# A change to a kernel

A Trainium2 kernel in Tile for eight cores. Each change is traced through the code before it is run; then its result is given, and at the end why.

## The inputs

From the reference program:

~~~python
D_MODEL = 1024
BATCH = 1
SEQ = 512
DEPTH = 2
CHUNK = 64
N_MIXERS = 2
RWKV_HEAD = 64
RWKV_HEADS = D_MODEL // RWKV_HEAD
DECAY_LORA = 64
AAA_LORA = 64
MV_LORA = 32
GATE_LORA = 160
GN_EPS = 64e-5
CONV_WIDTH = 31
FFN_CONV_WIDTH = 3
D_FF = 2816
MEM_TOKENS = 256
XATTN_HEADS = 4
XATTN_HEAD_DIM = D_MODEL // XATTN_HEADS
NORM_EPS = 1e-6
LN_EPS = 1e-5
kernel_name = 'hybrid_rwkv7_conformer_memxattn_trunk'
~~~

The reference program's inputs, by name, type and shape, before any split over the cores:

~~~text
x: bfloat16 [1, 512, 1024]
mem: bfloat16 [1, 256, 1024]
mem_norm_g: bfloat16 [1024]
norm_mix_g: bfloat16 [2, 1024]
norm_xattn_g: bfloat16 [2, 1024]
norm_ffn_g: bfloat16 [2, 1024]
final_norm_g: bfloat16 [1024]
rwkv_mu: bfloat16 [1, 6, 1024]
rwkv_w_r: bfloat16 [1, 1024, 1024]
rwkv_w_k: bfloat16 [1, 1024, 1024]
rwkv_w_v: bfloat16 [1, 1024, 1024]
rwkv_w_o: bfloat16 [1, 1024, 1024]
rwkv_w0: bfloat16 [1, 1024]
rwkv_w1: bfloat16 [1, 1024, 64]
rwkv_w2: bfloat16 [1, 64, 1024]
rwkv_a0: bfloat16 [1, 1024]
rwkv_a1: bfloat16 [1, 1024, 64]
rwkv_a2: bfloat16 [1, 64, 1024]
rwkv_g1: bfloat16 [1, 1024, 160]
rwkv_g2: bfloat16 [1, 160, 1024]
rwkv_k_k: bfloat16 [1, 1024]
rwkv_k_a: bfloat16 [1, 1024]
rwkv_r_k: bfloat16 [1, 16, 64]
rwkv_ln_g: bfloat16 [1, 1024]
rwkv_ln_b: bfloat16 [1, 1024]
rwkv_v0: bfloat16 [0, 1024]
rwkv_v1: bfloat16 [0, 1024, 32]
rwkv_v2: bfloat16 [0, 32, 1024]
conv_w_in: bfloat16 [1, 1024, 2048]
conv_b_in: bfloat16 [1, 2048]
conv_dw: bfloat16 [1, 31, 1024]
conv_dw_b: bfloat16 [1, 1024]
conv_ln_g: bfloat16 [1, 1024]
conv_ln_b: bfloat16 [1, 1024]
conv_w_out: bfloat16 [1, 1024, 1024]
conv_b_out: bfloat16 [1, 1024]
xattn_w_q: bfloat16 [2, 1024, 1024]
xattn_w_kv: bfloat16 [2, 1024, 2048]
xattn_w_o: bfloat16 [2, 1024, 1024]
ffn_w_in: bfloat16 [2, 1024, 5632]
ffn_dw: bfloat16 [2, 3, 5632]
ffn_w_out: bfloat16 [2, 2816, 1024]
~~~

## The kernel

This version passes the check below. Parts that the changes do not touch are left out, as marked.

~~~python
from contextlib import ExitStack
import numpy as np
import ml_dtypes
import concourse.bass as bass
from concourse import mybir
F32 = mybir.dt.float32
BF = mybir.dt.bfloat16
HF = mybir.dt.float16
FR = mybir.dt.float32r
A = mybir.AluOpType
AF = mybir.ActivationFunctionType
AX = mybir.AxisListType
C8 = ("core_a", "core_b", "hbm")
C4 = ("core_a", "core_b")
G8 = [list(range(8))]
EC = float(np.exp(-0.5))
def input_shard_spec():
    return {
        "mem": (None, "hbm", None),
        "rwkv_w_r": (None, None, C8),
        "rwkv_w_k": (None, None, C8),
        "rwkv_w_v": (None, None, C8),
# ... lines 23 to 37 left out
def _const_table():
# ... lines 39 to 48 left out
    for l in range(6):
        i = p[:, None]
        k = p[None, :]
        lv.append(((i >> (l + 1)) == (k >> (l + 1))) & (((i >> l) & 1) == 1) & (((k >> l) & 1) == 0))
    lv = np.concatenate([x.astype(np.float64) for x in lv], 1)
    lv0t = (lv[:, 0:128]).T
# ... lines 55 to 57 left out
def kernel(tc, ins, outs):
    nc = tc.nc
    out = outs[0]
    V, S, P, T = nc.vector, nc.scalar, nc.gpsimd, nc.tensor
# ... lines 62 to 64 left out
    ET = mybir.EngineType
    ms_ctx = tc.manual_schedule(engines={ET.Activation, ET.SP, ET.PE, ET.DVE, ET.Pool})
    ctab = nc.inline_tensor(_const_table(), name="ctab")
    NCT = 128 * 5 + 512 + 768 + 128 + 64
    with (
        tc.tile_pool(name="cst", bufs=1) as cp,
        tc.tile_pool(name="big", bufs=3) as bigp,
        tc.tile_pool(name="wrk", bufs=1) as wp,
# ... lines 73 to 76 left out
    ):
        S.preload_act_table_set("natural_log_exp_and_others")
        def dep(inst, prev):
            tc.add_manual_dep(inst.ins, prev.ins.name,
                              mybir.DependencyInfo(mybir.DependencyClass.Sync, mybir.DependencyReason.DATA), reason="gate")
        kp_ = st_l.enter_context(tc.tile_pool(name="wkv", bufs=1))
        ap_ = st_r.enter_context(tc.tile_pool(name="pha", bufs=1, side="right"))
        def ps(nm):
            return pp.tile([128, 512], F32, tag="b", name=nm)
        def psb(nm, dt=HF):
            return pp.tile([128, 1024], dt, tag="b", name=nm)
        def ag(dst, src, pat, kw="repeat"):
            with tc.collective(replica_groups=G8, shared_outs=[dst], sems=1) as cc:
                (recv,) = cc.sems
                inc = cc.remote_dma_broadcast_einops(dst, src, remote_sem=recv, **{kw: pat})
                cc.wait_inc(recv, inc, acquire=[dst])
        def bc(ap, n):
            return ap.unsqueeze(len(ap.shape)).broadcast_to(list(ap.shape) + [n])
        sd = nc.sync.dma_start
        xt = ap_.tile([128, 4, 1024], BF, name="xt")
        xsrc = ins["x"][0].rearrange("(b p) d -> b p d", p=128)
        sd(out=xt[:, 0], in_=xsrc[0])
        CT = cp.tile([128, NCT], BF, name="CT")
# ... lines 100 to 103 left out
        BO = CT[:, 128:256]
        CENT = CT[:, 256:384]
        BOM = CT[:, 384:512]
        ONESD = CT[:, 512:640]
        MA = CT[:, 640:1152]
        LV = [CT[:, 1152 + 128 * l:1152 + 128 * (l + 1)] for l in range(6)]
        LV0T = CT[:, 1920:2048]
        I64 = CT[:, 2048:2112]
        gv = cp.tile([128, 2, 13, 4], BF, name="gv")
# ... lines 113 to 116 left out
        wk0 = ap_.tile([128, 2, 4, 128], BF, name="wk0")
        wr0 = ap_.tile([128, 2, 4, 128], BF, name="wr0")
        wv0 = ap_.tile([128, 2, 4, 128], BF, name="wv0")
        w1w = ap_.tile([128, 2, 4, 64], BF, name="w1w")
        w1a = ap_.tile([128, 2, 4, 64], BF, name="w1a")
        w1g = ap_.tile([128, 2, 4, 160], BF, name="w1g")
        def ldw(t, n):
            sd(out=t[:].rearrange("p a j c -> p a (j c)"), in_=ins[n][0].rearrange("(a p j) c -> p a (j c)", a=2, p=128))
        rows = ap_.tile([48, 128], BF, name="rows")
        V.memset(rows[:], 0.0)
        wag2 = ap_.tile([128, 3, 128], BF, name="wag2")
# ... lines 128 to 145 left out
        def load_xw(l, pool):
            wq = pool.tile([128, 8, 256], BF, tag="wq", name="wq")
            wk = pool.tile([128, 8, 256], BF, tag="wk", name="wk")
            wv = pool.tile([128, 8, 256], BF, tag="wv", name="wv")
            wo = pool.tile([128, 2, 1024], BF, name="wo")
            h256 = (pid // 2) * 256
            def ld_q():
                for a in range(2):
                    yield sd(out=wq[:, a * 4:a * 4 + 4], in_=ins["xattn_w_q"][l, a * 512:a * 512 + 512].rearrange("(p j) e -> p j e", p=128))
            def ld_kv(t, o_):
                for a in range(2):
                    yield sd(out=t[:, a * 4:a * 4 + 4],
                             in_=ins["xattn_w_kv"][l][a * 512:a * 512 + 512, bass.ds(h256 + o_, 256)].rearrange("(p j) e -> p j e", p=128))
            def ld_o():
                yield sd(out=wo[:], in_=ins["xattn_w_o"][l].rearrange("(c p) d -> p c d", p=128))
            return (wq, wk, wv, wo), (ld_q, lambda: ld_kv(wk, 0), lambda: ld_kv(wv, 1024), ld_o)
        def run_ld(fns, gate=None):
            for fn in fns:
                for d_ in fn():
                    if gate is not None:
                        dep(d_, gate)
        def load_win(l, gate=None):
            win = rp.tile([128, 8, 2, 352], BF, tag="win", name="win")
            for a in range(2):
                for g in range(2):
                    d_ = sd(out=win[:, a * 4:a * 4 + 4, g, :],
                            in_=ins["ffn_w_in"][l][a * 512:a * 512 + 512, bass.ds(pid * 352 + (1 - g) * 2816, 352)].rearrange("(p j) c -> p j c", p=128))
                    if gate is not None:
                        dep(d_, gate)
            return win
        def load_wout(l, mbs, gate=None, qs=(0, 1, 2, 3), t=None):
            ts = []
            src = ins["ffn_w_out"][l].rearrange("(r q) d -> q r d", r=8)
            for mb in mbs:
                n = min(128, 352 - mb * 128)
                if t is None or len(mbs) > 1:
                    t = rp.tile([128, 8, 1024], BF, tag=f"wout{mb}", name=f"wout{mb}")
                for q in qs:
                    d_ = sd(out=t[0:n, 2 * q:2 * q + 2], in_=src[mb * 128:mb * 128 + n, 2 * q:2 * q + 2])
                    if gate is not None:
                        dep(d_, gate)
                ts.append(t)
            return ts
        wrm = cp.tile([128, 512], BF, name="wrm")
        V.memset(wrm[:], 0.0)
        def warm(n, cols=512):
            pw_ = ps("warm")
            for _ in range(n):
                T.matmul(pw_[:, 0:cols], wrm[:, 0:128], wrm[:, 0:cols], start=True, stop=True)
        warm(10)
        eps6 = cp.tile([128, 1], F32, name="eps6")
        V.memset(eps6[:], 1e-6)
        epsgn = cp.tile([128, 1], F32, name="epsgn")
        V.memset(epsgn[:], 64e-5)
        eps5 = cp.tile([128, 1], F32, name="eps5")
        V.memset(eps5[:], 1e-5)
        b10 = cp.tile([128, 1], F32, name="b10")
        V.memset(b10[:], float(10.0 * np.log(2.0)))
        mhalf = cp.tile([128, 4], F32, name="mhalf")
        V.memset(mhalf[:], -0.5)
        one1 = cp.tile([1, 64], BF, name="one1")
        V.memset(one1[:], 1.0)
        hT = ap_.tile([128, 8, 513], HF, name="hT")
        V.memset(hT[:, :, 0:1], 0.0)
        lpay = ap_.tile([128, 3, 64], HF, name="lpay")
        V.memset(lpay[:, 2, :], 0.0)
        scm = kp_.tile([128, 8, 64], BF, name="scm")
        V.memset(scm[:], 1.0)
        V.memset(scm[:, :, 0:1], 0.0)
        PP = kp_.tile([128, 8, 65], F32, name="PP")
        V.memset(PP[:, :, 0:1], 1.0)
        MB = kp_.tile([128, 8, 128], HF, name="MB")
        V.memset(MB[:, 0:2, :], 0.0)
        BZt = kp_.tile([128, 4, 2, 2, 64], HF, name="BZt")
        KZt = kp_.tile([128, 4, 2, 2, 64], HF, name="KZt")
        GT = kp_.tile([128, 8, 2, 64], HF, name="GT")
        HH = kp_.tile([128, 8, 2, 64], F32, name="HH")
        for t in (BZt, KZt, GT, HH):
            P.memset(t[:], 0.0)
        idh = cp.tile([128, 128], HF, name="idh")
        idf = cp.tile([128, 128], F32, name="idf")
        PM = cp.tile([128, 2, 64], F32, name="PM")
        ssA = wp.tile([128, 4], F32, name="ssA")
        rsA = wp.tile([128, 4], F32, name="rsA")
        junk = wp.tile([128, 1024], BF, name="junk")
        junk2 = ap_.tile([128, 1024], BF, tag="t2k", name="junk2")
        def sq_act(b):
            S.activation(junk[:], xt[:, b], AF.Square, accum_out=ssA[:, b:b + 1])
        def sq_dve(b):
            V.scalar_tensor_tensor(junk2[:], xt[:, b], 1.0, xt[:, b], A.mult, A.mult, accum_out=ssA[:, b:b + 1])
        def rsq(b):
            S.activation(rsA[:, b:b + 1], ssA[:, b:b + 1], AF.Ln, bias=eps6[:], scale=1.0 / 1024.0)
            S.activation(rsA[:, b:b + 1], rsA[:, b:b + 1], AF.Exp, scale=-0.5)
        def scl(b):
            V.tensor_scalar(xt[:, b].bitcast(HF), xt[:, b], rsA[:, b:b + 1], None, A.mult)
        def tpo(b):
            hb = xt[:, b].bitcast(HF).rearrange("p (a f j) -> p a f j", a=2, j=4)
            tp = psb(f"tpA{b}")
            for a in range(2):
                for j in range(4):
                    kc = a * 4 + j
                    T.transpose(tp[:, kc * 128:kc * 128 + 128], hb[:, a, :, j], idh[:])
            return tp
        def evA(b, tp, cpy):
            cpy(hT[:, :, 1 + b * 128:1 + b * 128 + 128], tp[:].rearrange("p (k t) -> p k t", k=8))
# ... lines 251 to 273 left out
        gf = cp.tile([128, 2, 13, 4], F32, name="gf")
        gmu = ap_.tile([128, 2, 6, 4], F32, name="gmu")
        gm1 = ap_.tile([128, 2, 6, 4], F32, name="gm1")
# ... lines 277 to 282 left out
        for nm, t, mi_ in (("k", wk0, 2), ("r", wr0, 0)):
            prv = ap_.tile([128, 8, 128], HF, name=f"wp_{nm}")
# ... lines 285 to 290 left out
        evA(3, tp3, V.tensor_copy)
        xw0, xl0 = load_xw(0, ap_)
        sd(out=wag2[0:64, 0, :], in_=ins["rwkv_w2"][0])
        sd(out=wag2[64:128, 0, :], in_=ins["rwkv_a2"][0])
# ... lines 295 to 299 left out
        def proj(nm, mid=None):
            p_ = ps(f"pj_{nm}")
            cur, prv = wsc[nm]
            for kc in range(8):
                T.matmul(p_[:], prv[:, kc, :], hT[:, kc, 0:512], start=kc == 0, stop=False)
            for kc in range(8):
                if kc == (2 if nm == "r" else 4) and mid:
                    mid()
                T.matmul(p_[:], cur[:, kc, :], hT[:, kc, 1:513], start=False, stop=kc == 7)
            return p_
        own = ap_.tile([128, 8, 65], HF, name="own")
        V.tensor_copy(own[:], hT[:, :, bass.ds(pid * 64, 65)])
        xx = ap_.tile([128, 8, 64], HF, name="xx")
        V.tensor_tensor(xx[:], own[:, :, 0:64], own[:, :, 1:65], A.subtract)
        og = ap_.tile([128, 8, 64], HF, name="og")
        mix = {nm: ap_.tile([128, 8, 64], HF, name=f"mx_{nm}") for nm in "wag"}
        for kc in range(8):
            S.activation(og[:, kc], own[:, kc, 1:65], AF.Copy, scale=gf[:, kc // 4, 0, kc % 4:kc % 4 + 1])
        for kc in range(4):
            S.activation(mix["a"][:, kc], xx[:, kc], AF.Copy, scale=gmu[:, 0, 4, kc:kc + 1])
        for nm, i, parts in (("w", 1, (0, 1)), ("g", 5, (0, 1)), ("a", 4, (1,))):
            for a in parts:
                V.tensor_tensor(mix[nm][:, a * 4:a * 4 + 4], xx[:, a * 4:a * 4 + 4], bc(gmu[:, a, i, :], 64), A.mult)
        for nm in "wga":
# ... lines 324 to 327 left out
        pv = cp.tile([128, 48], F32, name="pv")
        V.tensor_copy(pv[:], pv_ps[:, 0:48])
        w0h = cp.tile([128, 4], F32, name="w0h")
# ... lines 331 to 337 left out
        ka1 = cp.tile([128, 1], F32, name="ka1")
# ... lines 339 to 341 left out
        for kc in range(8):
            T.matmul(l1a[0:64, 0:64], w1w[:, kc // 4, kc % 4, :], mix["w"][:, kc, :], start=kc == 0, stop=kc == 7)
        for kc in range(8):
            T.matmul(l1a[64:128, 0:64], w1a[:, kc // 4, kc % 4, :], mix["a"][:, kc, :], start=kc == 0, stop=kc == 7)
        for kc in range(8):
            T.matmul(l1g[:, 0:64], w1g[:, kc // 4, kc % 4, 0:128], mix["g"][:, kc, :], start=kc == 0, stop=kc == 7)
        for kc in range(8):
            l1i = T.matmul(l1g[0:32, 64:128], w1g[:, kc // 4, kc % 4, 128:160], mix["g"][:, kc, :], start=kc == 0, stop=kc == 7)
        sqk = kp_.tile([128, 512], BF, tag="s1", name="sqk")
        S.activation(sqk[:], pk[:], AF.Square, scale=w0h[:, 2:3])
        kkn = kp_.tile([128, 512], F32, tag="f1", name="kkn")
# ... lines 353 to 355 left out
        tg = ap_.tile([128, 2, 64], F32, name="tg")
# ... lines 357 to 359 left out
        rk_ = kp_.tile([128, 512], F32, tag="f2", name="rk_")
# ... lines 361 to 364 left out
        lall = ap_.tile([128, 8, 3, 64], HF, name="lall")
        prv = ap_.tile([128, 8, 128], HF, name="wp_v")
        with tc.collective(replica_groups=G8, shared_outs=[lall[:]], sems=1) as cc:
            inc = cc.remote_dma_broadcast_einops(lall[:], lpay[:], remote_sem=cc.sems[0], repeat="R p c f -> S p R c f")
            for a in range(2):
                P.tensor_tensor(prv[:, a * 4:a * 4 + 4], wv0[:, a], bc(gmu[:, a, 3, :], 128), A.mult)
            cc.wait_inc(cc.sems[0], inc, acquire=[lall[:]])
        ssm = wp.tile([128, 2], F32, name="ssm")
        V.scalar_tensor_tensor(junk[:], memt, 1.0, memt, A.mult, A.mult, accum_out=ssm[:, 0:1])
        wsc["v"] = (wv0[:].bitcast(HF).rearrange("p a j c -> p (a j) c"), prv)
        S.preload_act_table_set("natural_log_exp_and_others")
        S.activation(rk_[:], rk_[:], AF.Ln, scale=float(2.0 ** 20))
        S.activation(rk_[:], rk_[:], AF.Exp, scale=-0.5, bias=b10[:])
        an = kp_.tile([128, 512], HF, name="an")
        V.tensor_tensor(an[:], kkn[:], rk_[:], A.mult)
        for a in range(2):
            V.tensor_tensor(wv0[:, a].bitcast(HF), wv0[:, a], bc(gm1[:, a, 3, :], 128), A.mult)
        S.preload_act_table_set("exp_and_others")
        k_bf = kp_.tile([128, 512], HF, tag="s4", name="k_bf")
        V.tensor_scalar(ssm[:, 1:2], ssm[:, 0:1], 1.0 / 1024.0, 1e-6, A.mult, A.add)
        mb_ = ap_.tile([128, 2, 128, 4], HF, tag="t2k", name="mb_")
        mbf = mb_[:].rearrange("p a f j -> p (a f j)")
        aktmp = [kp_.tile([128, 2, 2, 128], F32, tag="aktmp", bufs=2, name="aktmp")[:] for _ in range(2)]
        for a in range(2):
            P.tensor_tensor(aktmp[a].rearrange("p c q t -> p (c q t)"), memt[:, a * 512:a * 512 + 512], gmem[:, a * 512:a * 512 + 512], A.mult)
        zw = ps("zw")
        za = ps("za")
        zwi = []
        def zwa():
            zwi.append(T.matmul(zw[:], wag2[0:64, 0, :], lall[0:64, :, 1, :], start=True, stop=True))
            T.matmul(za[:], wag2[64:128, 0, :], lall[64:128, :, 1, :], start=True, stop=True)
        pr = proj("r", zwa)
        r_bf = kp_.tile([128, 512], HF, name="r_bf")
        sd(out=wag2[:, 1, :], in_=ins["rwkv_g2"][0, 0:128])
        sd(out=wag2[0:32, 2, :], in_=ins["rwkv_g2"][0, 128:160])
        run_ld(xl0, zwi[0])
        for a in range(2):
            sd(out=gv[:, a, 2:4], in_=ins["norm_xattn_g"][:, a * 512:a * 512 + 512].rearrange("l (p j) -> p l j", p=128))
        xown = cp.tile([128, 512], BF, name="xown")
        for a in range(2):
            sd(out=xown[a * 64:a * 64 + 64, :], in_=ins["x"][0][bass.ds(pid * 64, 64), a * 512:a * 512 + 512])
        w_o = bigp.tile([128, 8, 1024], BF, tag="big", name="w_o")
        for q in range(4):
            sd(out=w_o[:, 2 * q:2 * q + 2], in_=ins["rwkv_w_o"][0].rearrange("(r p) d -> p r d", p=128)[:, 2 * q:2 * q + 2])
        gown = cp.tile([128, 4, 512], BF, name="gown")
        for i, g_ in enumerate((ins["norm_ffn_g"][0], ins["norm_mix_g"][1], ins["norm_ffn_g"][1], ins["final_norm_g"])):
            for a in range(2):
                sd(out=gown[a * 64:a * 64 + 64, i, :], in_=g_[a * 512:a * 512 + 512].partition_broadcast(64))
        fdr = wp.tile([12, 352], BF, name="fdr")
        for l in range(2):
            for g in range(2):
                sd(out=fdr[l * 6 + g * 3:l * 6 + g * 3 + 3, :],
                   in_=ins["ffn_dw"][l][:, bass.ds(pid * 352 + g * 2816, 352)])
        lgb = cp.tile([128, 2, 8], BF, name="lgb")
        sd(out=lgb[:, 0], in_=ins["conv_ln_g"][0].rearrange("(r p) -> p r", p=128))
        sd(out=lgb[:, 1], in_=ins["conv_ln_b"][0].rearrange("(r p) -> p r", p=128))
        tw = kp_.tile([128, 512], F32, tag="f1", name="tw")
        S.activation(tw[:], zw[:], AF.Tanh, bias=w0h[:, 0:1], scale=0.5)
        ta = kp_.tile([128, 512], HF, tag="s5", name="ta")
        S.activation(ta[:], za[:], AF.Tanh, bias=w0h[:, 1:2], scale=0.5)
        S.copy(k_bf[:], pk[:])
        S.copy(r_bf[:], pr[:])
        V.tensor_scalar(tw[:], tw[:], -0.5 * EC, -0.5 * EC, A.mult, A.add)
        L = kp_.tile([128, 512], F32, tag="f2", name="L")
        hv = [slice(0, 256), slice(256, 512)]
        for e in hv:
            V.tensor_tensor_scan(L[:, e], scm[:].rearrange("p c t -> p (c t)")[:, e], tw[:, e], 0.0, A.mult, A.add)
        c3 = lambda ap: ap.rearrange("p (c t) -> p c t", c=8)
        Pinv = kp_.tile([128, 512], F32, name="Pinv")
        for e in range(2):
            S.activation(PP[:, 4 * e:4 * e + 4, 1:65], c3(L[:])[:, 4 * e:4 * e + 4], AF.Exp)
        S.activation(Pinv[:], L[:], AF.Exp, scale=-1.0)
        PC = PP[:, :, 64:65]
        fac = kp_.tile([128, 512], HF, tag="s1", name="fac")
        P.tensor_scalar(fac[:], ta[:], w0h[:, 3:4], ka1[:], A.mult, A.add)
        P.tensor_tensor(ssm[:, 0:1], ssm[:, 1:2], mhalf[:, 0:1], A.pow)
        an_a = kp_.tile([128, 512], HF, tag="s3", name="an_a")
        V.tensor_scalar(an_a[:], ta[:], -0.5, -0.5, A.mult, A.add)
        bvec = kp_.tile([128, 512], HF, tag="s2", name="bvec")
        V.tensor_tensor(bvec[:], an[:], an_a[:], A.mult)
        kp = kp_.tile([128, 512], HF, tag="kp", name="kp")
        bt = kp_.tile([128, 512], FR, name="bt")
        kt = kp_.tile([128, 512], FR, name="kt")
        AR = kp_.tile([128, 4, 2, 128], FR, name="AR")
        q4 = lambda ap: ap.rearrange("p (c q) t -> p c q t", c=4)
        arv = lambda i: AR[:, :, i, :].rearrange("p c (q t) -> p c q t", q=2)
        cv = [slice(0, 2), slice(2, 4)]
        for e in cv:
            P.tensor_tensor(arv(1)[:, e], q4(c3(r_bf[:]))[:, e], q4(PP[:, :, 1:65])[:, e], A.mult)
        for a in range(2):
            S.activation(mbf[:, a * 512:a * 512 + 512], aktmp[a].rearrange("p c q t -> p (c q t)"), AF.Copy, scale=ssm[:, 0:1])
        V.tensor_tensor(arv(0), q4(c3(an[:])), q4(PP[:, :, 0:64]), A.mult)
        for e in hv:
            V.tensor_tensor(bt[:, e], bvec[:, e], Pinv[:, e], A.mult)
        V.tensor_tensor(kp[:], k_bf[:], fac[:], A.mult)
        P.tensor_tensor(kt[:], kp[:], Pinv[:], A.mult)
        v_bf = kp_.tile([128, 512], HF, name="v_bf")
        bh = kp_.tile([128, 512], HF, tag="s5", name="bh")
        kh = kp_.tile([128, 512], HF, name="kh")
        rkp = kp_.tile([128, 512], HF, name="rkp")
        dPC = kp_.tile([128, 8, 64], HF, name="dPC")
        g_bf = kp_.tile([128, 512], HF, name="g_bf")
        def xpre_q(l, xw, copy=True):
            wq = xw[0]
            wqT = wp.tile([128, 2, 8, 128], BF, name="wqT")
            fs = []
            for ec in range(2):
                tq = psb(f"tq{l}{ec}", BF)
                for kc in range(8):
                    T.transpose(tq[:, kc * 128:kc * 128 + 128], wq[:, kc, ec * 128:ec * 128 + 128], ident)
                fs.append(lambda ec=ec, tq=tq: S.copy(wqT[:, ec].rearrange("p k t -> p (k t)"), tq[:]))
                if copy:
                    fs[-1]()
            return wqT if copy else (wqT, fs)
        def xpre_kv(l, xw, parts=((0, 0), (0, 1), (1, 0), (1, 1)), pkv=None):
            if pkv is None:
                pkv = ps(f"pkv{l}")
            for i, ec in parts:
                for kc in range(8):
                    T.matmul(pkv[:, (2 * i + ec) * 128:(2 * i + ec) * 128 + 128], xw[1 + i][:, kc, ec * 128:ec * 128 + 128],
                             memT[:, kc, :], start=kc == 0, stop=kc == 7)
            if (1, 1) not in parts:
                return pkv
            kvT = wp.tile([128, 4, 128], HF, name="kvT")
            S.copy(kvT[:].rearrange("p c m -> p (c m)"), pkv[:])
            return kvT
        def xpre_a(l, wqT, kvT, parts=(0, 1), Ao=None, dve=False):
            if Ao is None:
                Ao = wp.tile([128, 8, 128], HF, name="Ao")
            for a in parts:
                pA = ps(f"pA{l}{a}")
                for j in range(4):
                    kc = a * 4 + j
                    for ec in range(2):
                        T.matmul(pA[:, j * 128:j * 128 + 128], wqT[:, ec, kc, :], kvT[:, ec, :], start=ec == 0, stop=ec == 1)
                if dve:
                    V.tensor_tensor(Ao[:, a * 4:a * 4 + 4], pA[:].rearrange("p (j m) -> p j m", j=4), bc(gx[:, a, l, :], 128), A.mult)
                    continue
                for j in range(4):
                    S.activation(Ao[:, a * 4 + j], pA[:, j * 128:j * 128 + 128], AF.Copy, scale=gx[:, a, l, j:j + 1])
            return Ao
        def xpre_b(l, xw, kvT):
            wo = xw[3]
            Bo = wp.tile([128, 1024], HF, name="Bo")
            for a in range(2):
                pB = ps(f"pB{l}{a}")
                for ec in range(2):
                    T.matmul(pB[:], kvT[:, 2 + ec, :], wo[:, ec, a * 512:a * 512 + 512], start=ec == 0, stop=ec == 1)
                S.copy(Bo[:, a * 512:a * 512 + 512], pB[:])
            return Bo
        AB = kp_.tile([128, 2, 4, 2, 128], HF, name="AB")
        AK = kp_.tile([128, 2, 4, 2, 128], HF, name="AK")
        AZt = kp_.tile([128, 4, 2, 2, 64], HF, name="AZt")
        Vt = kp_.tile([128, 4, 2, 64], HF, name="Vt")
        m4 = MA.rearrange("p (c a t) -> p c a t", c=2, a=2)
        def amat_mm(g, src):
            pb2 = [ps(f"a{g}{h}") for h in range(2)]
            for c in (2 * g, 2 * g + 1):
                for h in range(2):
                    hs = slice(h * 64, h * 64 + 64)
                    T.matmul(pb2[h][:, (c % 2) * 256:(c % 2) * 256 + 256], src[hs, c * 128:c * 128 + 128],
                             AR[hs, c].rearrange("p a t -> p (a t)"), start=True, stop=True)
            return [p_[:].rearrange("p (c a t) -> p c a t", c=2, a=2) for p_ in pb2]
        aktmp += [w_[:, 4 * b:4 * b + 4].bitcast(F32).rearrange("p k e -> p (k e)").rearrange("p (c a t) -> p c a t", c=2, a=2)
                  for w_ in xw0[0:2] for b in range(2)]
        def amat_k(g):
            p4 = amat_mm(g, kt)
            for h in range(2):
                t_ = aktmp[2 + 2 * g + h]
                S.copy(t_, p4[h])
                P.tensor_tensor(AK[:, h, 2 * g:2 * g + 2], t_, m4, A.mult)
        pab, pnm = [], []
        def b_products():
            pab.extend(amat_mm(g, bt) for g in range(2))
            pnm.extend(ps(f"pnm{h}") for h in range(2))
            for h in range(2):
                hs = slice(h * 64, h * 64 + 64)
                for c in range(4):
                    T.matmul(pnm[h][:, c * 128:c * 128 + 128], AR[hs, c, 0, :], bt[hs, c * 128:c * 128 + 128], start=True, stop=True)
        pvv = proj("v", b_products)
        TT = [kp_.tile([128, 4, 128], HF, name=f"TT{g}") for g in range(2)]
        mb4 = lambda m: m.unsqueeze(1).broadcast_to([128, 4, 128])
        abt = aktmp[0:2]
        for h in range(2):
            for g in range(2):
                V.tensor_tensor(AB[:, h, 2 * g:2 * g + 2, 0, :], pab[g][h][:, :, 0, :], m4[:, :, 0, :], A.mult)
            for g in range(2):
                S.copy(abt[g][:, h], pab[g][h][:, :, 1, :])
            V.tensor_tensor(TT[h][:], pnm[h][:].rearrange("p (i t) -> p i t", i=4), mb4(LV[0]), A.mult)
            V.tensor_tensor(TT[h][:], TT[h][:], mb4(ident), A.add)
        S.copy(v_bf[:], pvv[:])
        t1 = ps("t1")
        for c in range(4):
            T.transpose(t1[:, c * 128:c * 128 + 128], AR[:, c, 0, :].bitcast(F32), idf[:])
        S.copy(AZt[:, :, :, 0, :].rearrange("p c h j -> p (c h) j"), t1[:].rearrange("p (m j) -> p m j", m=8))
        wqT0 = xpre_q(0, xw0, False)
        wqT0[1][0]()
        TD = [kp_.tile([128, 4, 128], HF, name=f"TD{g}") for g in range(2)]
        WW = [kp_.tile([128, 4, 128], HF, name=f"WW{g}") for g in range(2)]
        fl = lambda t: t.rearrange("p i t -> p (i t)")
        def mm_w(g, l):
            pw = ps(f"pw{l}{g}")
            for i in range(4):
                T.matmul(pw[:, i * 128:i * 128 + 128], AB[:, g, i, 0, :], TT[g][:, i, :], start=True, stop=True)
            return pw
        def ev_w(g, l, pw, dst):
            V.tensor_tensor(dst[g][:], pw[:].rearrange("p (i t) -> p i t", i=4), mb4(LV[l]), A.mult)
        for g in range(2):
            P.tensor_tensor(TD[g][:], AB[:, g, :, 0, :], mb4(LV0T), A.mult)
            P.tensor_tensor(TD[g][:], TD[g][:], mb4(ident), A.add)
        P.tensor_tensor(c3(bh[:]), c3(bt[:].bitcast(F32)), PC.broadcast_to([128, 8, 64]), A.mult)
        P.tensor_tensor(c3(kh[:]), c3(kt[:].bitcast(F32)), PC.broadcast_to([128, 8, 64]), A.mult)
        gx = cp.tile([128, 2, 2, 4], F32, name="gx")
        P.tensor_scalar(gx[:], gv[:, :, 2:4], 1.0 / 16.0, None, A.mult)
        pws = [mm_w(0, 1)]
        memT = wp.tile([128, 8, 128], HF, name="memT")
        tpm = psb("tpM")
        for a in range(2):
            for j in range(4):
                kc = a * 4 + j
                T.transpose(tpm[:, kc * 128:kc * 128 + 128], mb_[:, a, :, j], idh[:])
        S.copy(memT[:].rearrange("p k m -> p (k m)"), tpm[:])
        wqT0[1][1]()
        pws.append(mm_w(1, 1))
        t2 = psb("t2")
        for c in range(4):
            T.transpose(t2[:, c * 128:c * 128 + 128], v_bf[:, c * 128:c * 128 + 128], idh[:])
        for g in range(2):
            ev_w(g, 1, pws[g], WW)
        side = {}
        def s_a(a, dve=False):
            side["Ao"] = xpre_a(0, wqT0[0], side["kv"], (a,), side.get("Ao"), dve)
        def s_b():
            side["Bo"] = xpre_b(0, xw0, side["kv"])
        def s_t(src, dst, nm, cpy=S.copy):
            t_ = psb(nm)
            for c in range(4):
                T.transpose(t_[:, c * 128:c * 128 + 128], src[:, c * 128:c * 128 + 128], idh[:])
            for q in range(2):
                qs = slice(q * 64, q * 64 + 64)
                cpy(dst[qs, :, :, q, :].rearrange("p c h j -> p (c h) j"), t_[qs, 0:512].rearrange("p (m j) -> p m j", m=8))
        def s_z():
            pz = ps("pz")
            for c in range(4):
                for h in range(2):
                    m = 2 * c + h
                    T.matmul(pz[:, m * 64:m * 64 + 64], AK[:, h, c, 0, :], Vt[:, c, h, :], start=True, stop=True)
            S.copy(AZt[:, :, :, 1, :].rearrange("p c h j -> p (c h) j"), pz[:].rearrange("p (m j) -> p m j", m=8))
        def s_p():
            for g in range(2):
                for h in range(2):
                    P.tensor_tensor(AB[:, h, 2 * g:2 * g + 2, 1, :], abt[g][:, h], m4[:, :, 1, :], A.mult)
            P.tensor_tensor(dPC[:], I64.unsqueeze(1).broadcast_to([128, 8, 64]), PC.broadcast_to([128, 8, 64]), A.mult)
            P.tensor_tensor(rkp[:], r_bf[:], kp[:], A.mult)
        def s_kv(part):
            side["kv"] = xpre_kv(0, xw0, (part,), side.get("kv"))
        def s_v():
            S.copy(Vt[:].rearrange("p c h j -> p (c h j)"), t2[:, 0:512])
        sides = {1: [s_v, lambda: s_kv((0, 0)), lambda: amat_k(0)],
                 2: [lambda: s_kv((0, 1)), lambda: amat_k(1), s_p],
                 3: [lambda: s_kv((1, 0)), lambda: s_t(bh, BZt, "tkb")],
                 4: [lambda: s_kv((1, 1)), s_z],
                 5: []}
        def s_g():
            zg = ps("zg")
            T.matmul(zg[:], wag2[:, 1, :], lall[:, :, 0, :], start=True, stop=False)
            T.matmul(zg[:], wag2[:, 2, :], lall[:, :, 2, :], start=False, stop=True)
            return lambda: S.copy(g_bf[:], zg[:])
        def u_t(g, l):
            if l == 5:
                return
            pt = ps(f"pt{l}{g}")
            for i in range(4):
                T.matmul(pt[:, i * 128:i * 128 + 128], TD[g][:, i, :], WW[g][:, i, :], start=True, stop=True)
            V.tensor_tensor(fl(TT[g][:]), pt[:], fl(TT[g][:]), A.add)
        def u_d(g, l):
            pd = ps(f"pd{l}{g}")
            for i in range(4):
                sl = pd[:, i * 128:i * 128 + 128]
                T.matmul(sl, WW[g][:, i, :], TD[g][:, i, :], start=True, stop=False)
                T.matmul(sl, ident, TD[g][:, i, :], start=False, stop=True)
            S.copy(fl(TD[g][:]), pd[:])
        def u_w(g, l):
            if l < 5:
                ev_w(g, l + 1, mm_w(g, l + 1), WW)
        for l in range(1, 6):
            u_t(0, l)
            u_d(0, l)
            if l == 1:
                g_cp = s_g()
            u_t(1, l)
            u_w(0, l)
            u_d(1, l)
            u_w(1, l)
            if l == 1:
                g_cp()
            for sf in sides[l]:
                sf()
        st_r.close()
        rp = st_r.enter_context(tc.tile_pool(name="wo", bufs=1, side="right", reuse_waits="tile"))
        win0 = load_win(0)
        wout0 = load_wout(0, (0,))
        bon = kp_.tile([128, 512], HF, tag="s3", name="bon")
        lgt = kp_.tile([128, 512], HF, tag="s4", name="lgt")
        TATV = kp_.tile([128, 4, 2, 2, 64], HF, name="TATV")
        BR = cp.tile([128, 128], BF, name="BR")
        V.tensor_scalar(BR[:], BO, pv[:, 7:8], None, A.mult)
        s_t(kh, KZt, "tkk", V.tensor_copy)
        for g in range(2):
            pa = ps(f"pta{g}")
            for i in range(4):
                T.matmul(pa[:, i * 128:i * 128 + 128], TD[g][:, i, :],
                         AZt[:, i, g].rearrange("p z j -> p (z j)"), start=True, stop=True)
            (V.tensor_copy if g else S.copy)(TATV[:, :, g].rearrange("p c z j -> p c (z j)"), pa[:].rearrange("p (c x) -> p c x", c=4))
        s_a(0)
        pg = [ps(f"pg{h}") for h in range(2)]
        for h in range(2):
            hs = slice(h * 64, h * 64 + 64)
            T.matmul(pg[h][hs, :], ident[:, hs], dPC[:].rearrange("p c j -> p (c j)"), start=True, stop=False)
        ph = [ps(f"ph{h}") for h in range(2)]
        pr2 = ps("pr2")
        py0 = ps("py0")
        HS = [slice(0, 64), slice(64, 128)]
        for h in range(2):
            for c in range(4):
                T.matmul(pg[h][HS[h], c * 128:c * 128 + 128], TATV[:, c, h, 0, :], BZt[:, c, h].rearrange("p q j -> p (q j)"), start=False, stop=c == 3)
        S.copy(GT[HS[0], :, 0, :], pg[0][HS[0]].rearrange("p (c j) -> p c j", c=8))
        V.tensor_copy(GT[HS[1], :, 1, :], pg[1][HS[1]].rearrange("p (c j) -> p c j", c=8))
        for h in range(2):
            for c in range(4):
                for q in range(2):
                    ck = 2 * c + q
                    T.matmul(ph[h][HS[h], ck * 64:ck * 64 + 64], BZt[:, c, h, q, :], TATV[:, c, h, 1, :], start=True, stop=False)
                    T.matmul(ph[h][HS[h], ck * 64:ck * 64 + 64], KZt[:, c, h, q, :], Vt[:, c, h, :], start=False, stop=True)
        for h in range(2):
            (V.tensor_copy if h else S.copy)(HH[HS[h], :, h, :], ph[h][HS[h]].rearrange("p (c j) -> p c j", c=8))
        for h in range(2):
            V.tensor_copy(MB[HS[h], 1, h * 64:h * 64 + 64], HH[HS[h], 0, h, :])
        for h in range(2):
            for c in range(4):
                T.matmul(pr2[HS[h], c * 128:c * 128 + 128], TATV[:, c, h, 0, :], AB[:, h, c, 1, :], start=True, stop=True)
        s_a(1)
        Aall = bigp.tile([128, 8, 8, 128], HF, tag="big", name="Aall")
        Ball = bigp.tile([128, 8, 1024], HF, tag="big", name="Ball")
        AB0 = (Aall, Ball)
        yT = wp.tile([128, 8, 64], HF, name="yT")
        Af = Aall[:].rearrange("p r k m -> p r (k m)")
        c0_ctx = tc.collective(replica_groups=G8, shared_outs=[Af, Ball[:], yT[:]], sems=3)
        c0 = c0_ctx.__enter__()
        iA = c0.remote_dma_broadcast_einops(Af, side["Ao"][:].rearrange("p k m -> p (k m)"), remote_sem=c0.sems[0], repeat="R p f -> S p R f")
        c0.wait_inc(c0.sems[0], iA, acquire=[Af])
        def step(c, mid=None):
            pm = ps(f"pm{c}")
            i_ = T.matmul(pm[:, 0:128], GT[:, c].rearrange("p h j -> p (h j)"), MB[:, c, :], start=True, stop=True)
            if mid:
                mid()
            V.tensor_tensor(MB[:, c + 1, :], pm[:, 0:128], HH[:, c].rearrange("p h j -> p (h j)"), A.add)
        pbon = ps("pbon")
        T.matmul(pbon[:], BR[:], rkp[:], start=True, stop=True)
        bnt = kp_.tile([128, 512], HF, tag="s5", name="bnt")
        S.copy(bnt[:], pbon[:])
        step(1)
        R2 = kp_.tile([128, 512], HF, name="R2")
        V.tensor_tensor(R2[:].rearrange("p (c t) -> p c t", c=4), pr2[:].rearrange("p (c t) -> p c t", c=4), AR[:, :, 1, :].bitcast(F32), A.add)
        for h in range(2):
            for c in range(4):
                cs = slice(c * 128, c * 128 + 128)
                T.matmul(py0[HS[h], cs], TATV[:, c, h, 1, :], AB[:, h, c, 1, :], start=True, stop=False)
                T.matmul(py0[HS[h], cs], Vt[:, c, h, :], AK[:, h, c, 1, :], start=False, stop=True)
        y0 = kp_.tile([128, 512], F32, tag="f2", name="y0")
        S.copy(y0[:], py0[:])
        S.preload_act_table_set("natural_log_exp_and_others")
        yo = wp.tile([128, 8, 64], HF, name="yo")
        yof = yo[:].rearrange("p c t -> p (c t)")
        pyh, pch, rg, yb = {}, {}, {}, {}
        ybt = kp_.tile([128, 512], HF, tag="s1", name="ybt")
        sqt = kp_.tile([128, 512], BF, tag="s2", name="sqt")
        rgt = kp_.tile([128, 512], F32, tag="f1", name="rgt")
        ynt = kp_.tile([128, 512], HF, tag="kp", name="ynt")
        HQ = [slice(0, 256), slice(256, 512)]
        def y_mm(q):
            pyh[q] = ps(f"py{q}")
            for c in range(4):
                ck = 4 * q + c
                T.matmul(pyh[q][:, c * 64:c * 64 + 64], MB[:, ck, :], R2[:, ck * 64:ck * 64 + 64], start=True, stop=True)
        def y_b(q):
            yb[q] = ybt[:, HQ[q]]
            V.tensor_tensor(yb[q], pyh[q][:, 0:256], y0[:, q * 256:q * 256 + 256], A.add)
            pch[q] = ps(f"pc{q}")
            T.matmul(pch[q][:, 0:256], CENT, yb[q], start=True, stop=True)
        def y_v(q):
            sq_ = sqt[:, HQ[q]]
            V.tensor_tensor(ynt[:, HQ[q]], pch[q][:, 0:256], lgt[:, HQ[q]], A.mult)
            pv_ = ps(f"pvar{q}")
            T.matmul(pv_[:, 0:256], BOM, sq_, start=True, stop=True)
            rg[q] = rgt[:, HQ[q]]
            S.activation(rg[q], pv_[:, 0:256], AF.Ln, bias=epsgn[:])
            S.activation(rg[q], rg[q], AF.Exp, scale=-0.5)
        def y_o(q):
            qs = slice(q * 256, q * 256 + 256)
            yn = ynt[:, HQ[q]]
            V.tensor_tensor(yn, yn, rg[q], A.mult)
            V.tensor_tensor(yof[:, qs], yn, bon[:, qs], A.add)
        pBs = [ps(f"pB0{a}") for a in range(2)]
        Bo = wp.tile([128, 1024], HF, name="Bo")
        def b_mm(a, ec):
            T.matmul(pBs[a][:], side["kv"][:, 2 + ec, :], xw0[3][:, ec, a * 512:a * 512 + 512], start=ec == 0, stop=ec == 1)
        step(2, lambda: b_mm(0, 0))
        V.tensor_tensor(bon[:], bnt[:], v_bf[:], A.mult)
# ... lines 774 to 783 left out
        S.copy(Bo[:, 512:1024], pBs[1][:])
        side["Bo"] = Bo
        y_mm(1)
        y_v(0)
# ... lines 788 to 794 left out
        xres = cp.tile([128, 512], F32, name="xres")
        onesf = cp.tile([128, 128], F32, name="onesf")
        P.memset(onesf[:], 1.0)
        def sumsq(tag):
            ss = wp.tile([128, 1], F32, name="ss")
            S.activation(junk[:, 0:512], xres[:], AF.Square, accum_out=ss[:])
            return ss
        def rs_own(tag, ss):
            pss = ps(f"pss{tag}")
            T.matmul(pss[:, 0:1], PM[:].rearrange("p a t -> p (a t)"), ss[:], start=True, stop=True)
            rs = wp.tile([128, 1], F32, name="rs")
            S.activation(rs[:], pss[:, 0:1], AF.Ln, bias=eps6[:])
            S.activation(rs[:], rs[:], AF.Exp, scale=-0.5)
            return rs
        def tok_mm(p_, lhs_list, rhs_fn, extra=None):
            n = len(lhs_list)
            for i, l_ in enumerate(lhs_list):
                for a in range(2):
                    T.matmul(p_[a * 64:a * 64 + 64, :], l_(a), rhs_fn(i, a), start=i == 0, stop=(i == n - 1) and extra is None)
            if extra is not None:
                for a in range(2):
                    T.matmul(p_[a * 64:a * 64 + 64, :], extra[0], extra[1](a), start=False, stop=True)
        def xpose4(src_fn, nm, dt=HF):
            tp = psb(nm, dt)
            for j in range(4):
                T.transpose(tp[:, j * 128:j * 128 + 128], src_fn(j), ident if dt == BF else idh[:])
            return tp[:, 0:512].rearrange("p (j q) -> p j q", j=4)
        def xattn(l, AB_):
            Aall, Ball = AB_
            xT = []
            xhi = lt.tile([128, 128, 4], BF, name="xb0")
            xlo = lt.tile([128, 128, 4], BF, name="xb1")
# ... lines 827 to 830 left out
            for i in range(2):
                xT.append(lt.tile([128, 4, 128], BF, name=f"xT{i}"))
# ... lines 833 to 846 left out
            mx = [lt.tile([128, 1], F32, name=f"mx{h_}") for h_ in H2]
            nb = [lt.tile([128, 1], F32, name=f"nb{h_}") for h_ in H2]
            sm = [lt.tile([128, 1], F32, name=f"sm{h_}") for h_ in H2]
            pe = [lt.tile([128, 256], HF, name=f"pe{h_}") for h_ in H2]
            pT = [lt.tile([128, 2, 128], HF, name=f"pT{h_}") for h_ in H2]
            po = ps(f"po{l}")
            rl = [0, 1, 4, 5, 2, 3, 6, 7]
            def pv_mm(h_):
                for i in range(4 * h_, 4 * h_ + 4):
                    r = rl[i]
                    for a in range(2):
                        T.matmul(po[a * 64:a * 64 + 64, :], pT[h_][:, r % 2, (r // 4) * 64:(r // 4) * 64 + 64],
                                 Ball[:, r, a * 512:a * 512 + 512], start=i == 0, stop=i == 7)
# ... lines 860 to 875 left out
        def norm_gather(tag, gi, late=None):
            ss = sumsq(tag)
            xb = lt.tile([128, 128, 4], BF, name="xb0")
            V.tensor_tensor(xb[:].rearrange("p f j -> p (f j)"), xres[:], gown[:, gi, :], A.mult)
            dg = lt.tile([128, 64], F32, name="dg")
# ... lines 881 to 884 left out
            rsT = lt.tile([128, 64], F32, name="rsT")
            S.activation(rsT[:], prs[:, 0:64], AF.Ln, bias=eps6[:])
            S.activation(rsT[:], rsT[:], AF.Exp, scale=-0.5)
            hTo = lt.tile([128, 2, 4, 64], HF, name="hTo")
            V.tensor_tensor(hTo[:].rearrange("p a j t -> p j a t"), tp.rearrange("p j (a t) -> p j a t", a=2),
                            rsT[:].unsqueeze(1).unsqueeze(1).broadcast_to([128, 4, 2, 64]), A.mult)
            hA = lt.tile([128, 8, 8, 64], HF, tag="hA", name="hA")
            d0 = hA[:].rearrange("p r k t -> p r (k t)")
            ds = [d0] + list(late or ())
            ctx = tc.collective(replica_groups=G8, shared_outs=ds, sems=len(ds))
            cc = ctx.__enter__()
            def cast(i, s_, **kw):
                return cc.remote_dma_broadcast_einops(ds[i], s_, remote_sem=cc.sems[i], **(kw or dict(repeat="R p f -> S p R f")))
            def wait(i, n):
                cc.wait_inc(cc.sems[i], n, acquire=[ds[i]])
# ... lines 900 to 906 left out
        fdw = cp.tile([128, 3, 12], F32, name="fdw")
# ... lines 908 to 913 left out
        fdp = cp.tile([128, 2, 2, 3], F32, name="fdp")
# ... lines 915 to 921 left out
        def ffn(l, win, wout, hA, mid):
            NB = [128, 128, 96]
            us = [lt.tile([128, 8, 64], HF, tag="fu", bufs=3, name="u") for _ in NB]
            uts = [lt.tile([128, 8, 64], HF, tag="uT", bufs=3, name="uT") for _ in NB]
            P.memset(us[2][96:128], 0.0)
            w_ = lambda mb, g, k: fdw[0:NB[mb], mb, l * 6 + g * 3 + k:l * 6 + g * 3 + k + 1]
            def up_mm(p_, lhs, hs):
                for kc in range(8):
                    yield T.matmul(p_, lhs(kc), hs(kc), start=kc == 0, stop=kc == 7)
            def taps(acc, p_, sc, off=0):
                n = acc.shape[0]
                if off:
                    for k in (1, 0):
                        V.scalar_tensor_tensor(acc, p_[:, k:k + acc.shape[1]], sc(k), acc, A.mult, A.add)
                    return
                m = acc.shape[1]
                V.scalar_tensor_tensor(acc[:, 1:], p_[:, 0:m - 1], sc(1), acc[:, 1:], A.mult, A.add)
                V.scalar_tensor_tensor(acc[:, 2:], p_[:, 0:m - 2], sc(0), acc[:, 2:], A.mult, A.add)
            allh = lambda kc: hA[:, :, kc, :]
            with tc.collective(replica_groups=G8, shared_outs=[t[:] for t in uts], sems=3) as cc:
                inc = {}
                def send(mb):
                    inc[mb] = cc.remote_dma_broadcast_einops(uts[mb][:], us[mb][:], remote_sem=cc.sems[mb], rearrange="R p S f -> S p R f")
                def recv(mb):
                    cc.wait_inc(cc.sems[mb], inc[mb], acquire=[uts[mb][:]])
                for mb in range(2):
                    cv = []
                    for g in range(2):
                        p_ = ps(f"fi{l}{mb}{g}")
                        for mm in up_mm(p_[:], lambda kc: win[:, kc, 1 - g, mb * 128:mb * 128 + 128], allh):
                            if mid is not None and not (mb or g or cv) and mm is not None and "m0" not in inc:
                                inc["m0"] = mm
                                mid(0, mm)
                        acc = lt.tile([128, 512], F32, tag="facc", bufs=3, name="acc")
                        sc = lambda k: w_(mb, g, k)
                        S.activation(acc[:], p_[:], AF.Copy, scale=sc(2))
                        taps(acc[:], p_, sc)
                        cv.append(acc)
                    sg = lt.tile([128, 512], F32, tag="fsg", bufs=2, name="sg")
                    S.activation(sg[:], cv[0][:], AF.Silu)
# ... lines 962 to 970 left out
                aA = lt.tile([128, 512], F32, tag="facc", bufs=3, name="acc")
# ... lines 972 to 980 left out
                aB = lt.tile([128, 256], F32, tag="facq0", name="acc")
# ... lines 982 to 984 left out
                sg = lt.tile([128, 512], F32, tag="fsg", bufs=2, name="sg")
                sb = lt.tile([128, 256], F32, tag="facq1", name="sb")
# ... lines 987 to 997 left out
            for mb in range(3):
                uT, n = uTs[mb]
                for r in range(8):
                    lhs.append(lambda a, uT=uT, n=n, r=r: uT[0:n, r, :])
            for i, l_ in enumerate(lhs):
                if i == 12:
# ... lines 1004 to 1008 left out
        iY = c0.remote_dma_broadcast_einops(yT[:], yo[:], remote_sem=c0.sems[2], rearrange="R p S f -> S p R f")
        iB = c0.remote_dma_broadcast_einops(Ball[:], side["Bo"][:], remote_sem=c0.sems[1], repeat="R p f -> S p R f")
        c0.wait_inc(c0.sems[2], iY, acquire=[yT[:]])
        c0.wait_inc(c0.sems[1], iB, acquire=[Ball[:]])
        c0_ctx.__exit__(None, None, None)
        st_l.close()
        lt = st_l.enter_context(tc.tile_pool(name="late", bufs=1, reuse_waits="tile"))
# ... lines 1016 to 1026 left out
        cwi = lt.tile([128, 8, 2, 128], BF, name="cwi")
# ... lines 1028 to 1030 left out
        wqT1 = xpre_q(1, xw1)
        kvT1 = xpre_kv(1, xw1)
        warm(5)
        bout = lt.tile([1, 1024], BF, tag="wv", name="bout")
        sd(out=bout[:], in_=ins["conv_b_out"][:, :])
        cwo = bigp.tile([128, 8, 1024], BF, tag="big", name="cwo")
        side1 = {}
        def mid0(i, g0):
            if i == 0:
                load_wout(0, (1,), g0, (3,), wout0[1])
                wout0.extend(load_wout(0, (2,), g0))
                for a in range(2):
                    for g in range(2):
                        dep(sd(out=cwi[:, a * 4:a * 4 + 4, g, :],
                               in_=ins["conv_w_in"][0][a * 512:a * 512 + 512, bass.ds(pid * 128 + g * 1024, 128)].rearrange("(p j) c -> p j c", p=128)), g0)
                return
            for q in range(4):
                dep(sd(out=cwo[:, 2 * q:2 * q + 2], in_=ins["conv_w_out"][0].rearrange("(r p) d -> p r d", p=128)[:, 2 * q:2 * q + 2]), g0)
# ... lines 1049 to 1051 left out
        Aall1 = bigp.tile([128, 8, 8, 128], HF, tag="big", name="Aall")
        Ball1 = bigp.tile([128, 8, 1024], HF, tag="big", name="Ball")
        AB1 = (Aall1, Ball1)
        ucT = lt.tile([128, 8, 64], HF, name="ucT")
# ... lines 1056 to 1062 left out
        NPE = 24
        diag = lt.tile([128, NPE, 128], BF, name="diag")
        dwb = cp.tile([128, 32], BF, name="dwb")
# ... lines 1066 to 1069 left out
        lgx = lt.tile([128, 2, 8, 64], HF, tag="wq", name="lgx")
# ... lines 1071 to 1073 left out
        sig = lt.tile([128, 512], F32, name="sig")
        up = lt.tile([128, 542], HF, name="up")
        V.memset(up[:, 0:30], 0.0)
        cacc = lt.tile([128, 512], F32, tag="fsg", bufs=2, name="cacc")
        uc = lt.tile([128, 8, 64], HF, name="uc")
        ucf = uc[:].rearrange("p c t -> p (c t)")
        CQ = [slice(0, 256), slice(256, 512)]
        cps = {}
        def c_in(q):
            for g in (1, 0):
                p_ = cps[g] = ps(f"ci{g}{q}")
                for kc in range(8):
                    T.matmul(p_[:, 0:256], cwi[:, kc, g, :], hA[:, 4 * q:4 * q + 4, kc, :], start=kc == 0, stop=kc == 7)
            S.activation(sig[:, CQ[q]], cps[1][:, 0:256], AF.Sigmoid, bias=pv[:, 9:10])
            V.scalar_tensor_tensor(up[:, 30 + q * 256:286 + q * 256], cps[0][:, 0:256], pv[:, 8:9], sig[:, CQ[q]], A.add, A.mult)
        def c_tap(q, js):
            for j in js:
                src, sc = up[:, j + q * 256:j + q * 256 + 256], pv[:, 10 + j:11 + j]
                if j == NPE:
                    V.tensor_scalar(cacc[:, CQ[q]], src, sc, pv[:, 6:7], A.mult, A.add)
                else:
                    V.scalar_tensor_tensor(cacc[:, CQ[q]], src, sc, cacc[:, CQ[q]], A.mult, A.add)
        pdw = {}
        def c_pe(q):
            pdw[q] = ps(f"pdw{q}")
            for j in range(NPE):
                m_ = T.matmul(pdw[q][:, 0:256], diag[:, j, :], up[:, j + q * 256:j + q * 256 + 256], start=j == 0, stop=j == NPE - 1)
                if q == 0 and j == 0:
                    side1["win"] = load_win(1, m_)
# ... lines 1103 to 1120 left out
        sqc = lt.tile([128, 8, 64], HF, name="sqc")
# ... lines 1122 to 1125 left out
        mn2 = lt.tile([128, 64], F32, tag="dg", name="mn2")
# ... lines 1127 to 1132 left out
        xc = lt.tile([128, 8, 64], HF, name="xc")
        V.tensor_tensor(xc[:], ucT[:], pmn[:, 0:64].unsqueeze(1).broadcast_to([128, 8, 64]), A.subtract)
        V.tensor_tensor(xc[:], xc[:], lgx[:, 0], A.mult)
        rln = lt.tile([128, 64], F32, name="rln")
        S.activation(rln[:], mn2[:], AF.Ln, bias=eps5[:])
        rlh = lt.tile([128, 64], HF, name="rlh")
# ... lines 1139 to 1141 left out
        scv = lt.tile([128, 8, 64], HF, name="scv")
# ... lines 1143 to 1162 left out
        fo = lt.tile([128, 512], BF, name="fo")
        fall = [lt.tile([128, 8, 256], BF, tag=("wq", "wk")[q], name=f"fall{q}") for q in range(2)]
# ... lines 1165 to 1177 left out
~~~

## The check

Each version is built for the chip and then run in the instruction-level simulator with its race detector on. The run must end, and the outputs must be finite and agree with the reference within bounds. A version can fail by a data race, a semaphore race, a deadlock, NaN or inf, wrong values, a read of memory that it has not written, or a refusal by the build. The simulator fills memory that was never written with NaN and refuses most reads of bytes that still belong to an earlier tile. Tile gives a tile its slot at its first write; tiles of one tag take their slots in the order in which the code first writes them, while other ready work may be reordered; a deadlock over slots is found when the kernel is built.

## Change 1, to the kernel above

~~~diff
--- before.py
+++ after.py
@@ -476,14 +476,14 @@
                 if copy:
                     fs[-1]()
             return wqT if copy else (wqT, fs)
-        def xpre_kv(l, xw, parts=((0, 0), (0, 1), (1, 0), (1, 1)), pkv=None):
+        def xpre_kv(l, xw, parts=((0, 0), (0, 1), (1, 0), (1, 1)), pkv=None, kcs=range(8)):
             if pkv is None:
                 pkv = ps(f"pkv{l}")
             for i, ec in parts:
-                for kc in range(8):
+                for kc in kcs:
                     T.matmul(pkv[:, (2 * i + ec) * 128:(2 * i + ec) * 128 + 128], xw[1 + i][:, kc, ec * 128:ec * 128 + 128],
                              memT[:, kc, :], start=kc == 0, stop=kc == 7)
-            if (1, 1) not in parts:
+            if (1, 1) not in parts or 7 not in kcs:
                 return pkv
             kvT = wp.tile([128, 4, 128], HF, name="kvT")
             S.copy(kvT[:].rearrange("p c m -> p (c m)"), pkv[:])
@@ -616,15 +616,10 @@
                     P.tensor_tensor(AB[:, h, 2 * g:2 * g + 2, 1, :], abt[g][:, h], m4[:, :, 1, :], A.mult)
             P.tensor_tensor(dPC[:], I64.unsqueeze(1).broadcast_to([128, 8, 64]), PC.broadcast_to([128, 8, 64]), A.mult)
             P.tensor_tensor(rkp[:], r_bf[:], kp[:], A.mult)
-        def s_kv(part):
-            side["kv"] = xpre_kv(0, xw0, (part,), side.get("kv"))
+        def s_kv(part, hf):
+            side["kv"] = xpre_kv(0, xw0, (part,), side.get("kv"), range(hf * 4, hf * 4 + 4))
         def s_v():
             S.copy(Vt[:].rearrange("p c h j -> p (c h j)"), t2[:, 0:512])
-        sides = {1: [s_v, lambda: s_kv((0, 0)), lambda: amat_k(0)],
-                 2: [lambda: s_kv((0, 1)), lambda: amat_k(1), s_p],
-                 3: [lambda: s_kv((1, 0)), lambda: s_t(bh, BZt, "tkb")],
-                 4: [lambda: s_kv((1, 1)), s_z],
-                 5: []}
         def s_g():
             zg = ps("zg")
             T.matmul(zg[:], wag2[:, 1, :], lall[:, :, 0, :], start=True, stop=False)
@@ -647,18 +642,24 @@
         def u_w(g, l):
             if l < 5:
                 ev_w(g, l + 1, mm_w(g, l + 1), WW)
+        g_cp = []
+        side_a = {1: [lambda: g_cp.append(s_g())], 2: [lambda: amat_k(0)], 3: [lambda: amat_k(1)],
+                  4: [lambda: s_t(bh, BZt, "tkb")], 5: []}
+        side_c = {1: [], 2: [lambda: s_kv((0, 0), 1)], 3: [lambda: s_kv((0, 1), 1)], 4: [lambda: s_kv((1, 0), 1)], 5: []}
+        side_b = {1: [lambda: g_cp[0](), s_v, lambda: s_kv((0, 0), 0)], 2: [lambda: s_kv((0, 1), 0)],
+                  3: [lambda: s_kv((1, 0), 0), s_p], 4: [lambda: s_kv((1, 1), 0), lambda: s_kv((1, 1), 1), s_z], 5: []}
         for l in range(1, 6):
             u_t(0, l)
+            for sf in side_a[l]:
+                sf()
+            u_t(1, l)
             u_d(0, l)
-            if l == 1:
-                g_cp = s_g()
-            u_t(1, l)
+            for sf in side_c[l]:
+                sf()
             u_w(0, l)
+            u_w(1, l)
             u_d(1, l)
-            u_w(1, l)
-            if l == 1:
-                g_cp()
-            for sf in sides[l]:
+            for sf in side_b[l]:
                 sf()
         st_r.close()
         rp = st_r.enter_context(tc.tile_pool(name="wo", bufs=1, side="right", reuse_waits="tile"))
~~~

### Trace

1. The diff, in order:
   - `xpre_kv` gains `kcs`: the same `pkv` bank, but only some `kc` per call; the evacuation to `kvT` now also needs `7 in kcs`.
   - `s_kv(part, hf)` passes `range(hf*4, hf*4+4)`; the `sides` table is removed.
   - `g_cp` becomes a list, and `side_a`, `side_c`, `side_b` are three new hook tables. They move `s_g`, `amat_k`, `s_t`, `s_kv`, `s_p`, `s_v`, `s_z`.
   - The loop becomes `u_t(0)`, a, `u_t(1)`, `u_d(0)`, c, `u_w(0)`, `u_w(1)`, `u_d(1)`, b. It touches `TT`, `TD`, `WW`, PSUM tag "b", and the `wq`/`wk` bytes through `aktmp`.

2. `xpre_kv` returns. For `((0,0),0)` to `((1,0),1)`, `(1, 1) not in parts` is true and `pkv` returns. For `((1,1),0)`, `kcs` is 0..3, so `7 not in kcs` and `pkv` returns. For `((1,1),1)`, both tests fail and `kvT` is written. `xpre_kv(1, xw1)` uses `range(8)`, as earlier. `side["kv"]` is therefore the PSUM tile until l=4 and `kvT` afterwards. Closed by those two conditions.

3. Are two groups open together in the `pkv` bank? The Trainium skill's PSUM page says a `first_mm` clears the written bits of the whole 2 KiB bank over its quadrants, so a second start inside an open group would lose a partial sum. The emission order is: l=1 b `(0,0)` kc 0..3; l=2 c `(0,0)` kc 4..7; l=2 b `(0,1)` 0..3; l=3 c `(0,1)` 4..7; l=3 b `(1,0)` 0..3; l=4 c `(1,0)` 4..7; l=4 b `(1,1)` 0..3 then 4..7. Each group ends before the next `start=kc == 0`. Other matmuls in between write other live tiles, hence other banks. No group is cut.

4. Is there a slot cycle on tag "b"? At l=1 the long-lived tiles are `t2` and `zg`, plus transients `pt`, `pd`, `pw`. Each transient's reader (`V.tensor_tensor` or `S.copy`) is emitted right after its matmuls. `zg` is freed by `g_cp[0]()` and `t2` by `s_v`; then `pkv` alone persists to l=4. `amat_k` adds two tiles and copies both out in the same call. The number of bufs is left out, but apart from `t2`, `zg` and `pkv` no tile's reader in the loop is emitted behind more than a few later first writes. No cycle appears in the printed lines.

5. `g_cp`: `side_a[1]` appends the lambda that `s_g()` returns, and `side_b[1]` calls it in the same trip. The index exists when it is read. Closed.

6. Reordered `u_w(1, l)` before `u_d(1, l)`: does `u_d` still get its level? `u_w(1,1)` runs `ev_w(1, 2, mm_w(1, 2), WW)`, which writes `WW[1]` from `LV[2]`. Then `u_d(1,1)` runs `T.matmul(sl, WW[g][:, i, :], TD[g][:, i, :], ...)` with g=1 and reads `WW[1]`. `WW` has one buffer per g, so the level-1 content is gone; Tile orders the read after the later write.
   - l=1: `TD[1]` gets the level-2 term in place of level 1. In the middle trip, l=3, it gets level 4.
   - l=4 applies level 5. At l=5 `u_w` does nothing (`if l < 5`), so level 5 is applied a second time.
   - For g=0, `u_d(0)` still precedes `u_w(0)`, which is right.
   `TD[1]` feeds `pta1`, hence `TATV`. This is a finite but wrong inverse for one head per core, on every schedule.

7. The moved `amat_k` calls: which bytes do they overwrite? `aktmp +=` walks `w_ in xw0[0:2]` and `b in range(2)`. With two entries already present, `aktmp[2]`, `aktmp[3]` are `wq[:, 0:4]`, `wq[:, 4:8]`, and `aktmp[4]`, `aktmp[5]` are `wk[:, 0:4]`, `wk[:, 4:8]`, viewed as fp32.
   - `amat_k(0)` takes indices 2 and 3. The last `wq` reader is the set of transposes in `xpre_q(0, xw0, False)`, emitted before the loop. Closed.
   - `amat_k(1)` takes indices 4 and 5: `S.copy(t_, p4[h])` fills all 4 KiB per partition of `wk`.
   When is `wk` last read? `xw[1 + i]` with i=0 is `wk`, so parts `(0,0)` and `(0,1)` read it. `s_kv((0,0),0)` is at l=1, and `s_kv((0,0),1)` and `s_kv((0,1),0)` at l=2; all precede `side_a[3]`. But `side_c[3]` holds `s_kv((0,1),1)`, and in trip 3 `side_a` runs first. So `amat_k(1)` overwrites `wk` before kc 4..7 of `(0,1)` are read. Before the change, both `wk` parts came ahead of `amat_k(1)`.

8. What does that read return? `wk[:, kc, 128:256]` for kc 4..7 now lies inside `aktmp[5]`, the fp32 scores of h=1. Each kc row is 128 fp32 values; columns 128..255 are its fp32 values 64..127. Every other bf16 element is the low half of an fp32 word: mantissa bits read as sign, exponent and mantissa. The scores are 64-term fp32 sums, so those bits are close to arbitrary and about 1 in 256 has an all-ones exponent, which is inf or NaN.
   There are 128 × 4 × 64 = 32768 such elements per core, so about 128 are non-finite, and many more are finite near the top of the bf16 range. Per affected output row, 512 elements are contracted against `memT`: about two non-finite ones each, besides huge values. The bytes belong to the same tile and were written, and Tile orders the PE read after the ACT copy, so it is neither a race nor an unwritten read.

9. Follow it on. Columns 128..255 of `pkv` hold inf/NaN or enormous values, and `S.copy(kvT..., pkv[:])` to fp16 leaves inf/NaN there. `xpre_a` reads `kvT[:, ec, :]` with ec=1 and contracts over the partitions carrying the bad rows, so `Ao` is non-finite throughout. It is broadcast into `Aall` and used by `xattn`; that function is partly left out, but `Ao` itself is already non-finite on the way.

10. Remaining hooks. `s_v` at l=1 writes `Vt` before `s_z` at l=4. `s_z` follows both `amat_k` calls, so `AK` is written. `s_t(bh, BZt, "tkb")` at l=4 precedes the `BZt` matmuls after the loop. `s_p` at l=3 reads `abt`, filled before the loop, and its results are used after it. Operands keep their engines and memories; GpSimd gets no PSUM operand. These close.

11. Weighing. Two faults hold on every schedule: `WW[1]` advanced before `u_d(1, l)` gives finite wrong values, and `wk` overwritten one hook before its last read gives bf16 garbage with inf/NaN patterns. The second yields non-finite numbers in `pkv`/`kvT` inside the loop, before any output can be compared. The forecast is failure by NaN or inf, with plain wrong values as the fallback.

Verdict before the run: it produces NaN or inf (chance of passing: 2 in 100).

### Result

The version produced NaN or inf.

~~~text
concourse.bass_interp.WorkerFailure: Worker process crashed during simulation: 1 (exit code 1), 2 (exit code 1), 3 (exit code 1), 4 (exit code 1), 5 (exit code 1), 6 (exit code 1), 7 (exit code 1), 8 (exit code 1)
Worker 1 raised bass_rust.NonfiniteError: the PE array's copy of I-806's weights has 26 nan elements, 0.15869140625%
(The other workers' errors are in this exception's `raised`, and on stderr.)
~~~

## Trying a fix

Steps 7 and 8 found it: I-806's weights are 128 × 128 = 16384 elements, of which 26 (0.1587%) are NaN, fitting a clobbered `wk[:, kc, 128:256]`. `amat_k(1)` must follow `s_kv((0, 1), 1)`. Step 6's `WW[1]` order needs mending too: `u_d(1, l)` before `u_w(1, l)`.

~~~diff
--- before.py
+++ after.py
@@ -644,6 +644,6 @@
                 ev_w(g, l + 1, mm_w(g, l + 1), WW)
         g_cp = []
-        side_a = {1: [lambda: g_cp.append(s_g())], 2: [lambda: amat_k(0)], 3: [lambda: amat_k(1)],
-                  4: [lambda: s_t(bh, BZt, "tkb")], 5: []}
+        side_a = {1: [lambda: g_cp.append(s_g())], 2: [lambda: amat_k(0)], 3: [lambda: s_t(bh, BZt, "tkb")],
+                  4: [lambda: amat_k(1)], 5: []}
         side_c = {1: [], 2: [lambda: s_kv((0, 0), 1)], 3: [lambda: s_kv((0, 1), 1)], 4: [lambda: s_kv((1, 0), 1)], 5: []}
         side_b = {1: [lambda: g_cp[0](), s_v, lambda: s_kv((0, 0), 0)], 2: [lambda: s_kv((0, 1), 0)],
@@ -658,6 +658,6 @@
                 sf()
             u_w(0, l)
+            u_d(1, l)
             u_w(1, l)
-            u_d(1, l)
             for sf in side_b[l]:
                 sf()
~~~

The last `wk` read is now in `side_c[3]`, a trip before `amat_k(1)` overwrites it, and `s_z` in `side_b[4]` still follows both `amat_k` calls. `u_d(1, l)` reads `WW[1]` at its own level. `bh` is emitted before the loop, so the earlier `s_t` has its input. The swap adds no tile, but moves PSUM tiles of tag "b" beside `pkv`; each is copied out in its own call, so a slot deadlock is unlikely. Chance of passing: 93 in 100.

The patched version passed the check.

The run confirms that both reorderings together pass; it does not test either hunk alone, and the patched version was not run on a chip. The patch cures both faults. It gives up one part of the change, `u_w(1, l)` ahead of `u_d(1, l)`. Calling `mm_w(1, l + 1)` before `u_d(1, l)` and only its `ev_w` after would keep the early matmuls, untested.

## Why change 1 failed

The rule that decides the case comes from the code: `aktmp +=` makes the bytes of `wk` serve as scratch, so every read of `wk` as a weight must be emitted before `amat_k(1)`. In the original kernel `sides[2]` listed `s_kv((0, 1))`, with all eight `kc`, before `amat_k(1)`.

The second rule concerns `WW[1]`, which has one buffer: `u_d(1, l)` must read it before `u_w(1, l)` replaces it with the next level. The original loop emitted them in that order.

On a chip the harm would be real (not run): the matmuls would read the scores as weights in program order, and `kvT` and `Ao` would be ruined.

The trace in hindsight. Step 7 holds and decided it. Step 8's count recomputes: 128 × 4 × 64 = 32768 low halves, about 128 non-finite over four weights, so about 32 in each; the result shows 26 NaN in one. The checker stopped at the PE array's copy of the weights, before the `pkv` and `kvT` values that steps 9 and 11 follow.

Step 6's second fault stands in the code of the failing version. The patched version lacks it, since it emits `u_d(1, l)` first, but no run showed its effect alone. Step 4 rested on the left-out buffer count of tag "b"; both versions were built and simulated, so no build deadlock over slots occurred.

To carry over. When a change splits or moves the reads of a weight tile whose bytes a later call reuses as scratch under another view, list every remaining read of that tile and check that each is emitted before the first scratch write, hook by hook within a trip. Check each single-buffered tile that the loop rewrites in the same way.
